# A change to a kernel

A Trainium2 kernel in raw Bass. Each change is traced through the code before it is run; then its result is given, and at the end why.

## The inputs

From the reference program:

~~~python
D_MODEL = 1024
BATCH = 1
SEQ = 512
DEPTH = 2
GRID_W = 64
CTX_LEN = 256
N_MIXERS = 2
GQA_HEADS = 16
GQA_KV_HEADS = 4
GQA_GROUP = GQA_HEADS // GQA_KV_HEADS
GQA_HEAD_DIM = D_MODEL // GQA_HEADS
MLA_HEADS = 16
MLA_Q_RANK = (3 * D_MODEL) // 8
MLA_KV_RANK = D_MODEL // 4
MLA_NOPE_DIM = 64
MLA_ROPE_DIM = 32
MLA_V_DIM = 64
FFN_HIDDEN = 4 * D_MODEL
ROPE_THETA = 10000.0
Q_BLOCK = 128
NORM_EPS = 1e-6
DEEPNORM_ALPHA = (2.0 * DEPTH) ** 0.25
DEEPNORM_BETA = (8.0 * DEPTH) ** -0.25
DEPTH_2 = 1
GLA_HEADS = 4
GLA_DK = D_MODEL // 16
GLA_DV = D_MODEL // 8
GLA_RANK = 16
GLA_GATE_NORM = 16.0
ML_HEADS = 4
ML_DK = D_MODEL // 16
ML_DV = D_MODEL // 8
ML_CONV = 4
S5_GROUP = 16
S5_WIDTH = D_MODEL // 2
S5_GROUPS = S5_WIDTH // S5_GROUP
S5_STATE = 64
S5_DT_MIN = 0.001
S5_DT_MAX = 0.1
CHUNK = 64
FFN_HIDDEN_2 = ((8 * D_MODEL + 767) // 768) * 256
N_BRANCH = 3
RMS_EPS = 1e-6
IN_DIM = sum(IN_SIZES)
_drawn_inputs = setup_inputs
def setup_inputs(seed=0):
    out = dict(first_inputs(seed))
    for name, value in second_inputs(seed + 1).items():
        if name != "x":
            out[name + "_2"] = value
    return out
def setup_inputs(seed=0):
    import zlib
    import numpy as np
    out = dict(_drawn_inputs(seed))
    spreads = {}
    factors = {'gqa_q_norm': 8.0,
     'gqa_k_norm': 8.0,
     'mla_q_norm': 8.0,
     'mla_kv_norm': 8.0,
     'ml_conv_b_2': 2.891,
     'ml_i_b_2': 5.979,
     's5_lam_re_2': 200.0,
     's5_glu_b_2': 38.403,
     'branch_gate_b_2': 8.0,
     's5_lam_im_2': 34.496,
     's5_log_step_2': 44.32,
     's5_b_re_2': 48.704,
     's5_b_im_2': 45.248,
     's5_c_re_2': 45.128,
     's5_c_im_2': 47.688}
    for name, (base, spread) in spreads.items():
        noise = np.random.default_rng([zlib.crc32(name.encode()), seed]).standard_normal(out[name].shape)
        drawn = base * np.exp(spread * noise) if base else spread * noise
        out[name] = jnp.asarray(drawn.astype(out[name].dtype))
    for name, factor in factors.items():
        out[name] = (out[name] * factor).astype(out[name].dtype)
    return out
~~~

## The kernel

This version passes the check below. Parts that the changes do not touch are left out, as marked.

~~~python
import itertools
from contextlib import ExitStack
import numpy as np
import concourse.bass as bass
from concourse import mybir
F32 = mybir.dt.float32
I8 = mybir.dt.uint8
BF = mybir.dt.bfloat16
I32 = mybir.dt.int32
ALU = mybir.AluOpType
ACT = mybir.ActivationFunctionType
AX = mybir.AxisListType
# ... lines 13 to 20 left out
class Done:
    counting = True
    def __init__(self, sem, by=1):
        self.sem, self.by, self.at = sem, by, {}
        self.again()
# ... lines 26 to 45 left out
def rope_tables(rot, copies, pad):
# ... lines 47 to 51 left out
    for pos in (row, col):
        ang = (pos[:, None] * inv[None, :]).astype(np.float32).T
# ... lines 54 to 99 left out
def build(nc, a, out):
    ctx = ExitStack()
    with ctx:
        dones = []
        def done(name, by=1):
            dones.append(Done(ctx.enter_context(nc.semaphore(name)), by))
# ... lines 106 to 118 left out
        def sb(name, shape, dt=F32):
            return ctx.enter_context(nc.sbuf_tensor(name, shape, dt))
# ... lines 121 to 125 left out
        GT = sb("GT", [128, 4, 512])
# ... lines 127 to 130 left out
        STATS = sb("STAT", [128, 1280])
# ... lines 132 to 134 left out
        PS = ctx.enter_context(nc.psum_tensor("PS", [128, 8, 512], F32))
# ... lines 136 to 160 left out
        rings = {"dense": singles(*range(6)), "five": singles(*range(5)), "small": singles(6, 7), "side": singles(7), "side5": singles(5),
                 "S": [(0, 1), (2, 3)], "T": singles(4, 5), "T3": singles(4, 5, 7), "O": singles(6), "O2": singles(7), "columns": singles(0), "first": singles(2, 3), "x": singles(4, 5, 6, 7),
                 "last": singles(*range(8)), "mix": singles(*range(5)), "mix0": singles(0), "mix2": singles(0, 1), "mixs": singles(1, 2, 3, 4), "mixh": singles(3, 1, 2, 0), "mix4": singles(4), "mix3": singles(2, 3, 4), "s5": singles(5, 6), "s5y": singles(7)}
        turn_of, used_by, bank_of = {}, {}, {}
        def bank(e, ring, name):
            i = turn_of.get(ring, 0)
            turn_of[ring] = i + 1
            place = rings[ring][i % len(rings[ring])]
            for b in place:
                old = ("free", used_by.get(b))
                for reader in (ac, dv):
                    if old in reader.at:
                        reader.wait_ge(e, old)
                used_by[b] = name
            bank_of[name] = place[0]
            return bank_of[name]
# ... lines 177 to 266 left out
        def sums(e, tag, src, units, nks, rhs, segs, then=None, whole=False, ring="dense", first=0, front=None):
            for i, (c0, nc_, ms) in enumerate(units):
# ... lines 269 to 271 left out
                for c, nk in enumerate(nks):
# ... lines 273 to 275 left out
                    for key, off, M in ms:
                        for s in segs:
                            if k0 == 0:
                                banks[key, s] = bank(e, ring, (tag, key, s))
# ... lines 280 to 363 left out
        def setup_sp(e):
# ... lines 365 to 381 left out
            e.dma_start(EB[:, 0:1024].rearrange("p (a n) -> p a n", n=512), a["k_turn"][0:2].rearrange("a p n -> p a n")).then_inc(at_turn[0].sem, at_turn[0].mark("gqa"))
        def setup_act(e):
            for t in range(6):
                src = a["x"][0, t * 128:(t + 1) * 128, :] if t < 4 else a["ctx"][0, (t - 4) * 128:(t - 3) * 128, :]
# ... lines 386 to 458 left out
        def ada_pe(e, name, t, ring="side"):
# ... lines 460 to 462 left out
            if k == 0:
                bank(e, ring, (name, "sums", g))
# ... lines 465 to 474 left out
        def ada_turn_pe(e, name, g, ring="side"):
            bank(e, ring, ("turned", name, g))
# ... lines 477 to 519 left out
        def beside_sum(stage, n):
# ... lines 521 to 523 left out
            unit, r = divmod(n, sums)
            name, t = ts[unit * per + per - 1] if unit * per < len(ts) else (None, 0)
            return ts[unit * per + r] if name and r < per else None, (name, t // 8) if r == per and t % 8 == 7 else None
# ... lines 527 to 565 left out
        def summed_pe(e, r, ring):
            bank(e, ring, ("summed", r))
# ... lines 568 to 574 left out
        def round_turn_pe(e, r, ring):
            bank(e, ring, ("round turned", r))
# ... lines 577 to 723 left out
        def qkv_pe(e):
# ... lines 725 to 770 left out
            linear(e, "qkv", a["gqa_w_qkv"][0], QKV, [8], h_in, (0, 1), then, ring="five", first=1, front=front)
# ... lines 772 to 827 left out
                pe.wait_ge(e, ("head", u))
                e.activation(sq, ps(bank_of["head", u], n), LN, bias=epsc, scale=1.0 / 64).then_inc(ac.sem, ac.mark(("free", ("head", u))))
                ac.wait_ge(e)
                e.activation(sq, sq, EXP, scale=-0.5).then_inc(ac.sem, ac.mark(("rstd", u)))
            def third(u):
                key, s = QU[u]
                raw, sq, n = qkv_bufs(u)
                dv.wait_ge(e, ("turned", u))
                if key < 8:
                    e.activation(q_halves(u)[0], raw, COPY).then_inc(ac.sem, ac.mark(("q0", u)))
                    return
                mk = key - 8
                e.activation(k_at(2 * mk, s, LO)[0], raw[LO], COPY).then_inc(ac.sem, ac.mark())
                e.activation(k_at(2 * mk + 1, s, HI)[0], raw[HI], COPY).then_inc(ac.sem, ac.mark(("k0", u)))
            def v(j):
                pe.wait_ge(e, ("v", j))
                e.activation(VH[0][:, j, :, 0:64], ps(bank_of["v", j], 256).rearrange("p (h n) -> p h n", n=64), COPY).then_inc(ac.sem, ac.mark(("v0", j)))
            qkv_steps(first, second, third, v, beside)
        def qkv_dve(e):
            def first(u):
                key, s = QU[u]
                raw, sq, n = qkv_bufs(u)
                if u > 5:
                    old = QU[u - 6][0]
                    (po if old < 8 else dv).wait_ge(e, ("q low" if old < 8 else "k", u - 6))
                ac.wait_ge(e, ("sq", u))
                e.tensor_scalar(raw, ps(bank_of["qkv", key, s], n), qg if key < 8 else kg, 0.125 if key < 8 else 1.0, MUL, MUL).then_inc(dv.sem, dv.mark(("raw", u), ("free", ("qkv", key, s))))
            def beside(u):
                if u % 4 == 1 and u < NQ:
                    low_halves(e, next_tiles("qkv", QU[u][0] // 2))
                if u == 17:
                    ada_dve(e, "ada0", 1)
            def second(u):
                raw, sq, n = qkv_bufs(u)
                ac.wait_ge(e, ("rstd", u))
                dv.wait_ge(e, ("raw", u))
                e.tensor_tensor(raw, raw, sq, MUL).then_inc(dv.sem, dv.mark(("normed", u), *([("turned", u)] if QU[u][1] else [])))
            def third(u):
                key, s = QU[u]
                raw, sq, n = qkv_bufs(u)
                if s == 0:
                    if u == 0:
                        at_turn[0].wait_ge(e, "gqa")
                    pe.wait_ge(e, ("swap", u))
                    dv.wait_ge(e, ("normed", u))
                    e.tensor_tensor(sq, ps(bank_of["swap", u], n), TURN[:, 1, :], MUL).then_inc(dv.sem, dv.mark(("free", ("swap", u))))
                    po.wait_ge(e, ("cos", u))
                    dv.wait_ge(e)
                    e.tensor_tensor(raw, raw, sq, ADD).then_inc(dv.sem, dv.mark(("turned", u)))
                if key < 8:
                    return
                mk = key - 8
                ac.wait_ge(e, ("k0", u))
                dv.wait_ge(e, ("turned", u))
                e.tensor_tensor(k_at(2 * mk, s, LO)[1], raw[LO], k_at(2 * mk, s, LO)[0], SUB).then_inc(dv.sem, dv.mark())
                e.tensor_tensor(k_at(2 * mk + 1, s, HI)[1], raw[HI], k_at(2 * mk + 1, s, HI)[0], SUB).then_inc(dv.sem, dv.mark())
                dv.wait_ge(e)
                for h in range(2):
                    e.tensor_copy(k_at(2 * mk, s, HI)[h], k_at(2 * mk, s, LO)[h]).then_inc(dv.sem, dv.mark())
                    e.tensor_copy(k_at(2 * mk + 1, s, LO)[h], k_at(2 * mk + 1, s, HI)[h]).then_inc(dv.sem, dv.mark(("k", u)))
            def v(j):
                ac.wait_ge(e, ("v0", j))
                e.tensor_tensor(VH[1][:, j, :, 0:64], ps(bank_of["v", j], 256).rearrange("p (h n) -> p h n", n=64), VH[0][:, j, :, 0:64], SUB).then_inc(dv.sem, dv.mark(("vv", j), ("free", ("v", j))))
            qkv_steps(first, second, third, v, beside)
        def qkv_pool(e):
            pe.wait_ge(e, ("ada0", "sums", 0))
            e.memset(VH[0][:, :, :, 64:65], 1.0).then_inc(po.sem, po.mark())
            e.memset(VH[1][:, :, :, 64:65], 0.0).then_inc(po.sem, po.mark("v ones"))
            at_turn[0].wait_ge(e, "gqa")
            for u in range(NQ):
                key, s = QU[u]
                raw, sq, n = qkv_bufs(u)
                if s == 0:
                    pe.wait_ge(e, ("swap", u))
                    e.tensor_tensor(raw, raw, TURN[:, 0, :], MUL).then_inc(po.sem, po.mark(("cos", u)))
                if key < 8:
                    ac.wait_ge(e, ("q0", u))
                    e.tensor_tensor(q_halves(u)[1], raw, q_halves(u)[0], SUB).then_inc(po.sem, po.mark(("q low", u)))
        class Pass:
            def __init__(self, tag, qtiles, keys, OT, q, k, v, O, sums, stacked):
# ... lines 908 to 913 stand in the diff
                g, i = divmod(r, 4 * self.nq)
                return 4 * g + i % 4, i // 4
            def sums(self, r, n=1):
                o = self.sums0 + r % 8
                return SM[:, o:o + n]
            def O_at(self, g):
                return at(("O", self.tag, g), 4 * self.width).rearrange("p (h n) -> p h n", n=self.width)
            def out(self, g):
                h, j = self.unit(4 * g)
                o = self.qtiles[j] * 128
                return [H[:, i, h // 2:h // 2 + 2, o:o + 128] for i in range(2)]
        class Attention:
            def __init__(self, tag, order, P, PT):
                self.tag, self.order, self.P, self.PT = tag, order, P, PT
                self.n = len(order)
                self.steps = self.n + 7
            def scores_at(self, u):
                return at(("S", self.tag, u), self.order[u][0].keys[1])
            def p(self, u):
                return self.P[u % 3][:, 0:self.order[u][0].keys[1]]
            def pt(self, u, i):
                a_, b_ = self.order[u][0].parts[i]
                return [self.PT[u % 3][:, j, a_:b_, :] for j in range(2)]
            def turned_at(self, u, i):
                a_, b_ = self.order[u][0].parts[i]
                return at(("T", self.tag, u, i), (b_ - a_) * 128).rearrange("p (k n) -> p k n", n=128)
            def largest(self, u):
                return SM[:, 684 + u % 4:685 + u % 4]
            def last_part(self, u):
                return len(self.order[u][0].parts) - 1
            def group_at(self, u):
                if 0 <= u < self.n and self.order[u][1] % 4 == 3:
                    A, r = self.order[u]
                    return A, r // 4
        def attention_pe(e, Q):
            t = Q.tag
            def scores(u):
                A, r = Q.order[u]
                h, j = A.unit(r)
                q, k = A.q(e, h, A.qtiles[j]), A.k(e, h)
                bank(e, "S", ("S", t, u))
                k0, n = A.keys
                for c0, c1 in [(0, 512), (512, n)] if n > 512 else [(0, n)]:
                    o, x = at(("S", t, u), c1 - c0, c0), [x[:, k0 + c0:k0 + c1] for x in k]
                    if A.stacked:
                        e.matmul(o, q, x[0], start=True, stop=False)
                        m = e.matmul(o, q, x[1], start=False, stop=True)
                    else:
                        m = mm3(e, o, q, x, True, True)
                m.then_inc(pe.sem, pe.mark(("S", t, u)))
            def turn(u):
# ... lines 965 to 971 stand in the diff
            def weigh(u):
                A, r = Q.order[u]
                h, j = A.unit(r)
                if r % 4 == 0:
                    bank(e, A.O, ("O", A.tag, r // 4))
                o = at(("O", A.tag, r // 4), A.width, A.width * (r % 4))
                dv.wait_ge(e, ("low", t, u))
                for k in range(A.nk):
# ... lines 980 to 986 stand in the diff
                m.then_inc(pe.sem, pe.mark(("OT", A.tag, g)))
            for i in range(Q.steps):
                if i < Q.n:
                    scores(i)
                if 0 <= i - 2 < Q.n:
                    turn(i - 2)
                if 0 <= i - 3 < Q.n:
                    weigh(i - 3)
                if whole := Q.group_at(i - 6):
                    out_turn(*whole)
        QUARTERS = {6 + 4 * q: q for q in range(4)}
        def attention_act(e, Q, done):
            t = Q.tag
            def exponent(u):
                A, r = Q.order[u]
                if u > 2:
                    pe.wait_ge(e, ("T", t, u - 3, Q.last_part(u - 3)))
                dv.wait_ge(e, ("max", t, u))
                if A.stacked:
                    e.activation(Q.p(u), Q.scores_at(u), EXP, bias=Q.largest(u)).then_inc(ac.sem, ac.mark(("exp", t, u), ("free", ("S", t, u))))
                    return
                if r > 7:
                    dv.wait_ge(e, ("out", A.tag, r // 4 - 2))
                e.activation(Q.p(u), Q.scores_at(u), EXP, bias=Q.largest(u), accum_out=A.sums(r)).then_inc(ac.sem, ac.mark(("exp", t, u), ("free", ("S", t, u))))
            def high(u):
                for i in range(len(Q.order[u][0].parts)):
                    if u > 2:
                        pe.wait_ge(e, ("W", t, u - 3))
                    pe.wait_ge(e, ("T", t, u, i))
                    e.activation(Q.pt(u, i)[0], Q.turned_at(u, i), COPY).then_inc(ac.sem, ac.mark(("high", t, u, i)))
            def out_high(A, g):
                pe.wait_ge(e, ("OT", A.tag, g))
                e.activation(A.out(g)[0], at(("OT", A.tag, g), 256).rearrange("p (k n) -> p k n", n=128), COPY).then_inc(ac.sem, ac.mark(("out high", A.tag, g)))
            for i in range(Q.steps):
                if 0 <= i - 1 < Q.n:
                    exponent(i - 1)
                if 0 <= i - 2 < Q.n:
                    high(i - 2)
                if i in QUARTERS:
                    pe.wait_ge(e, done)
                    high_quarter(e, QUARTERS[i])
                if whole := Q.group_at(i - 6):
                    out_high(*whole)
        def attention_dve(e, Q):
            t = Q.tag
            def divide(u, A, g):
                sums = A.sums(4 * g, 4)
                ac.wait_ge(e, ("exp", t, u))
                if A.stacked:
                    pe.wait_ge(e, ("O", A.tag, g))
                    e.reciprocal(sums, A.O_at(g)[:, :, 64]).then_inc(dv.sem, dv.mark())
                else:
                    e.reciprocal(sums, sums).then_inc(dv.sem, dv.mark())
                    pe.wait_ge(e, ("O", A.tag, g))
                if g > 1:
                    pe.wait_ge(e, ("OT", A.tag, g - 2))
                dv.wait_ge(e)
                e.tensor_tensor(A.OT[g % 2].rearrange("p (h n) -> p h n", n=64), A.O_at(g)[:, :, 0:64], sums.unsqueeze(2).to_broadcast([128, 4, 64]), MUL).then_inc(dv.sem, dv.mark(("out", A.tag, g), ("free", ("O", A.tag, g))))
            def largest(u):
                if u > 3:
                    ac.wait_ge(e, ("exp", t, u - 4))
                pe.wait_ge(e, ("S", t, u))
                e.tensor_reduce(Q.largest(u), Q.scores_at(u), AX.X, MAX, negate=True).then_inc(dv.sem, dv.mark(("max", t, u)))
            def low(u):
                for i in range(len(Q.order[u][0].parts)):
                    hi, lo = Q.pt(u, i)
                    ac.wait_ge(e, ("high", t, u, i))
                    e.tensor_tensor(lo, Q.turned_at(u, i), hi, SUB).then_inc(dv.sem, dv.mark(("low", t, u), ("free", ("T", t, u, i))))
            def out_low(A, g):
                hi, lo = A.out(g)
                ac.wait_ge(e, ("out high", A.tag, g))
                e.tensor_tensor(lo, at(("OT", A.tag, g), 256).rearrange("p (k n) -> p k n", n=128), hi, SUB).then_inc(dv.sem, dv.mark(("o", A.tag, g), ("free", ("OT", A.tag, g))))
            for i in range(Q.steps):
                if whole := Q.group_at(i - 4):
                    divide(i - 4, *whole)
                if i < Q.n:
                    largest(i)
                if 0 <= i - 2 < Q.n:
                    low(i - 2)
                if i in QUARTERS:
                    low_quarter(e, QUARTERS[i])
                if whole := Q.group_at(i - 6):
                    out_low(*whole)
        GP = [arena(13848 + i * 768, 768) for i in range(3)]
        GPT = [arena2(9216 + i * 768, 6, 128) for i in range(3)]
        GOT = [arena(16152 + i * 256, 256) for i in range(4)]
        def gqa_q(e, h, j):
            u = QU.index((h // 2, 0 if j < 4 else 1))
            at_q[u % 6].wait_ge(e, ("q", u))
            return q_[:, h % 2, h // 2, j * 128:(j + 1) * 128]
        def gqa_k(e, h):
            i = 8 + h // 8
            dv.wait_ge(e, ("k", QU.index((i, 0))), ("k", QU.index((i, 1))))
            return [k_[:, i, h // 4, :] for i in range(2)]
        def gqa_v(base):
            def v(e, k, h):
                dv.wait_ge(e, ("vv", base + k))
                po.wait_ge(e, "v ones")
                return [VH[i][:, base + k, h // 4, :] for i in range(2)]
# ... lines 1086 to 1092 stand in the diff
        def of_tokens(buf, s):
            return buf[:, SEG[s][0]:SEG[s][0] + SEG[s][1]]
        def shift_at(s):
            return of_tokens(STATS, s)
        factor_at = shift_at
        def part_sums_at(s):
            return of_tokens(EB, s)
        mean_at = part_sums_at
        QUARTER = [GT[:, i // 2, 256 * (i % 2):256 * (i % 2) + 256] for i in range(8)]
        NORMED = [QUARTER[i] for i in (0, 1, 6, 7)]
        def square_at(f, s, segs):
            if f > 5:
                return QUARTER[2 * PARTS[segs].index(s) + f - 6]
            return GT[:, f % 4 if len(segs) == 1 else 2 * s + f % 2, 0:SEG[s][1]]
        def xs_name(tag, f, p):
            return ("xs", tag, f, p if f > 5 else SEG_OF[p])
        SUMS_OF = [mat["head64"], mat["swap64"]]
        def halves_dve(e):
            pe.wait_ge(e, ("head", NQ - 1), *[("swap", u) for u in range(NQ) if QU[u][1] == 0])
            for m, r, v in ((0, LO, 1.0), (0, HI, 0.0), (1, LO, 0.0), (1, HI, 1.0)):
                e.memset(SUMS_OF[m][r, :], v).then_inc(dv.sem, dv.mark("halves"))
        def out_sums_pe(e, tag, src, nks, rhs, segs, ring="dense"):
            P, ns = PARTS[segs], len(segs)
            n_ = iter(range(6 * ns + 2 * len(P)))
            def shift(s):
                b = bank(e, ring, ("shift", tag, s))
                dv.wait_ge(e, ("gated", tag, 0, s))
                e.matmul(ps(b, SEG[s][1]), mat["mean"], seg(X, 0, s), start=True, stop=True).then_inc(pe.sem, pe.mark(("shift", tag, s)))
            def two_tiles(i, s):
                if i == 0:
                    bank(e, "small", ("two", tag, s))
                b, n = bank_of["two", tag, s], SEG[s][1]
                dv.wait_ge(e, ("xs", tag, 2 * i + 1, s))
                ac.wait_ge(e, ("sq", tag, 2 * i + 1, s))
                for j, x in enumerate([seg(X, 2 * i, s), seg(X, 2 * i + 1, s), square_at(2 * i, s, segs), square_at(2 * i + 1, s, segs)]):
                    m = e.matmul(ps(b, n, slice(32 * j, 32 * j + 32)), mat["mean"][:, 0:32], x, start=i == 0, stop=i == 2)
                m.then_inc(pe.sem, pe.mark(("two", tag, i, s)))
            def late(p):
                bank(e, "small", ("mean", tag, p))
                bank(e, ring, ("mean square", tag, p))
                dv.wait_ge(e, "halves")
                ac.wait_ge(e, ("part sums", tag, SEG_OF[p]))
                e.matmul(at(("mean", tag, p), 256), SUMS_OF[0], part_sums_at(p), start=True, stop=False)
                dv.wait_ge(e, ("xs", tag, 6, p))
                e.matmul(at(("mean", tag, p), 256), mat["mean"], seg(X, 6, p), start=False, stop=False)
                e.matmul(at(("mean square", tag, p), 256), SUMS_OF[1], part_sums_at(p), start=True, stop=False)
                ac.wait_ge(e, ("sq", tag, 6, p))
                e.matmul(at(("mean square", tag, p), 256), mat["mean"], square_at(6, p, segs), start=False, stop=False).then_inc(pe.sem, pe.mark(("late", tag, p)))
            def final(p):
                dv.wait_ge(e, ("xs", tag, 7, p))
                e.matmul(at(("mean", tag, p), 256), mat["mean"], seg(X, 7, p), start=False, stop=True).then_inc(pe.sem, pe.mark(("mean", tag, p)))
                ac.wait_ge(e, ("sq", tag, 7, p))
                e.matmul(at(("mean square", tag, p), 256), mat["mean"], square_at(7, p, segs), start=False, stop=True).then_inc(pe.sem, pe.mark(("mean square", tag, p)))
            def then(e, f, s):
                n = next(n_)
                beside_pe(e, tag, n)
                if n - 1 in range(ns):
                    shift(n - 1)
                for i in range(2):
                    if n - 2 - (2 * i + 1) * ns in range(ns):
                        two_tiles(i, n - 2 - (2 * i + 1) * ns)
            linear(e, tag, src, OUT[:3], nks, rhs, segs, then, ring=ring, front=lambda e, i, c: weighed_pe(e, tag, (i, c)))
            c0, nc_, ms = OUT[3]
            k0, kt = 0, sum(nks)
            for c, nk in enumerate(nks):
                w, hi, lo = tile(e, (tag, 3, c), src[k0 * 128:(k0 + nk) * 128, c0:c0 + nc_], nk, nc_)
                weighed_pe(e, tag, (3, c))
                for i, p in enumerate(P):
                    for key, off, M in ms:
                        if k0 == 0:
                            bank(e, ring, (tag, key, p))
                        for k in range(nk):
                            m = mm3(e, ps(bank_of[tag, key, p], 256), (hi[:, k, off:off + M], lo[:, k, off:off + M]), rhs(e, k0 + k, p), k0 + k == 0, k0 + k == kt - 1)
                        names = [(tag, key, p)] if k0 + nk == kt else []
                        if (key, p) == (7, P[-1]):
                            names.append(("w", w))
                        if names:
                            m.then_inc(pe.sem, pe.mark(*names))
                        if k0 + nk < kt:
                            continue
# ... lines 1173 to 1179 left out
        def first_sums_pe(e, tag, src, unit, segs, before, beside, ring="dense"):
            c0, nc_, ms = unit
            w, hi, lo = tile(e, (tag, 0, 0), src[:, c0:c0 + nc_], 8, nc_)
            beside()
            for p in PARTS[segs]:
                s = SEG_OF[p]
                o = 256 if p == 3 else 0
                if p != 3:
                    for key, _, _ in ms:
                        bank(e, ring, (tag, key, s))
# ... lines 1190 to 1195 left out
        def out_sums_act(e, tag, nks, segs, mod, following, old):
            P, last = PARTS[segs], len(nks) - 1
# ... lines 1198 to 1225 left out
            square(6, P[0])
            part_sums(0)
            square(7, P[0])
            if len(segs) > 1:
                part_sums(1)
            for n in range(6 * len(segs), 6 * len(segs) + 2 * len(P)):
# ... lines 1232 to 1234 left out
            for i, p in enumerate(P):
# ... lines 1236 to 1242 left out
                if p != P[-1]:
                    square(6, P[i + 1])
                for f in range(8):
                    if mod:
                        high(f, p)
                    if f == 2 and p != P[-1]:
                        square(7, P[i + 1])
                        high_halves(e, next_tiles(tag, 3, last))
                    if f == 3 and p == P[-1] and following:
# ... lines 1252 to 1254 left out
        def out_sums_dve(e, tag, nks, segs, i, j, x_by, ln, mod, following):
            P, last = PARTS[segs], len(nks) - 1
# ... lines 1257 to 1280 left out
            def scaled(f, p):
                m = 8 * P.index(p) + f
                ac.wait_ge(e, ("factor", tag, p))
                dv.wait_ge(e, ("centred", tag, f, p))
                if mod:
                    if m > 3:
                        dv.wait_ge(e, ("h", tag, (m - 4) % 8, P[(m - 4) // 8]))
# ... lines 1288 to 1323 left out
            gate(6, P[0])
            gate(7, P[0])
            if tag != "wo0":
                low_halves(e, next_tiles(tag, 3, last))
            for n, p in enumerate(P):
                after = P[n + 1] if p != P[-1] else None
# ... lines 1330 to 1336 left out
                if tag == "wo0" and n == 0:
                    for n_ in range(6 * ns, 6 * ns + 2 * len(P)):
# ... lines 1339 to 1567 left out
        MPT = [arena2(20480 + i * 768, 6, 128) for i in range(3)]
        MOT = [arena(22784 + i * 256, 256) for i in range(2)]
        MP = [GT[:, :, :].rearrange("p a b -> p (a b)")[:, i * 768:(i + 1) * 768] for i in range(2)] + [STATS[:, 0:768]]
# ... lines 1571 to 1595 left out
        def mla_in_pe(e):
# ... lines 1597 to 1611 left out
            pe.at["h read: mla"] = pe.n
# ... lines 1613 to 1649 left out
        def mla_in_dve(e):
# ... lines 1651 to 1663 left out
            at_turn[1].wait_ge(e, "mla")
# ... lines 1665 to 1671 left out
        def mla_in_pool(e):
            at_table.wait_ge(e, ("table", 15))
            dv.wait_ge(e, ("centred", "w20", 7, 1))
            e.dma_start(TURN, a["k_turn"][2:4].rearrange("a p n -> p a n")).then_inc(at_turn[1].sem, at_turn[1].mark("mla"))
            dv.wait_ge(e, ("h", "w20", 7, 1))
            zeros_pool(e, AR[:, 0:12288], 384)
            at_turn[1].wait_ge(e, "mla")
# ... lines 1679 to 1775 left out
                    next(kn)
            assert next(kn, "none") == "none"
        def heads_act(e):
            for i, m, s in groups(QN, (0,)):
                high_halves(e, next_tiles("qn", i))
                pe.wait_ge(e, ("qn", m, 0))
                for h in (2 * m, 2 * m + 1):
                    r = own_rows(h)[0]
                    e.activation(qT[r, 0, h, :], ps(bank_of["qn", m, 0], 512, r), COPY, scale=96.0 ** -0.5).then_inc(ac.sem, ac.mark(("mq0", h)))
            for m in range(4):
                high_halves(e, next_tiles("qpe", 0))
                rope_act(e, "qpe", m)
                if m in (1, 2):
                    rope_act2(e, "qpe", m - 1)
            def k_high(i, m, s):
                pe.wait_ge(e, ("kn", m, s))
                for h in (2 * m, 2 * m + 1):
                    r = own_rows(h)[0]
                    e.activation(kT[r, 0, h, SEG[s][0]:SEG[s][0] + SEG[s][1]], ps(bank_of["kn", m, s], SEG[s][1], r), COPY).then_inc(ac.sem, ac.mark(("mk0", h, s)))
            high_halves(e, through("uv"))
            for n in range(FRONT):
                k_high(*KU[n])
                if n == 0:
                    rope_act2(e, "qpe", 2)
            for n, (j, b) in enumerate(UV):
                v = v_at(j, 0, b)
                pe.wait_ge(e, ("uv", j, b))
                if j > 3:
                    po.wait_ge(e, ("cos32", "qpe", 3))
                e.activation(v, as_v(v, ps(bank_of["uv", j, b])), COPY).then_inc(ac.sem, ac.mark(("mv0", j, b)))
                if n == 0:
                    rope_act2(e, "qpe", 3)
                for k in beside_uv(n):
                    k_high(*k)
                if n == 1:
                    high_halves(e, through("kn", 1))
        def as_v(v, x):
            return x.rearrange("p (f h n) -> p f h n", f=2, n=64) if len(v.shape) == 4 else x.rearrange("p (h n) -> p h n", n=64)
        def heads_dve(e):
            for i, m, s in groups(QN, (0,)):
                low_halves(e, next_tiles("qn", i))
                for h in (2 * m, 2 * m + 1):
                    r = own_rows(h)[0]
                    ac.wait_ge(e, ("mq0", h))
                    e.scalar_tensor_tensor(out=qT[r, 1, h, :], in0=ps(bank_of["qn", m, 0], 512, r), scalar=96.0 ** -0.5, in1=qT[r, 0, h, :], op0=MUL, op1=SUB).then_inc(dv.sem, dv.mark(("mq", h), ("free", ("qn", m, 0))))
            for m in range(3):
                low_halves(e, next_tiles("qpe", 0))
                rope_dve(e, "qpe", m)
                if m == 2:
                    low_halves(e, through("uv"))
                rope_dve2(e, "qpe", m)
            def k_low(i, m, s):
                for h in (2 * m, 2 * m + 1):
                    r = own_rows(h)[0]
                    k = [kT[r, x, h, SEG[s][0]:SEG[s][0] + SEG[s][1]] for x in range(2)]
                    ac.wait_ge(e, ("mk0", h, s))
                    e.tensor_tensor(k[1], ps(bank_of["kn", m, s], SEG[s][1], r), k[0], SUB).then_inc(dv.sem, dv.mark(("mk", h, s), ("free", ("kn", m, s))))
            for n in range(FRONT):
                k_low(*KU[n])
            for n, (j, b) in enumerate(UV):
                v = v_at(j, 1, b)
                ac.wait_ge(e, ("mv0", j, b))
                e.tensor_tensor(v, as_v(v, ps(bank_of["uv", j, b])), v_at(j, 0, b), SUB).then_inc(dv.sem, dv.mark(("mv", j, b), ("free", ("uv", j, b))))
                if n == 0:
                    rope_dve(e, "qpe", 3)
                    rope_dve2(e, "qpe", 3)
                for k in beside_uv(n):
                    k_low(*k)
                if n == 1:
                    low_halves(e, through("kn", 1))
        def mla_q(e, h, j):
            at_qpe[h // 4].wait_ge(e, "qpe")
            po.wait_ge(e, "zeros")
            dv.wait_ge(e, ("mq", h))
            return [qT[:, i, h, j * 128:(j + 1) * 128] for i in range(2)]
        def mla_k(e, h):
            at_kpe.wait_ge(e, "kpe")
            dv.wait_ge(e, ("mk", h, 0), ("mk", h, 1))
            return [kT[:, i, h, :] for i in range(2)]
        def mla_v(e, k, h):
            dv.wait_ge(e, ("mv", k, h // 8))
            return [v_of(k, i, h) for i in range(2)]
        LAYER2 = Pass("mla", [0, 1, 2, 3], (0, 768), MOT, mla_q, mla_k, mla_v, "O", 688, False)
        MLA = Attention("mla", [(LAYER2, r) for r in range(64)], MP, MPT)
        def mla_pe(e):
            heads_pe(e)
            attention_pe(e, MLA)
        def mla_act(e):
            heads_act(e)
            for m in range(4):
                at_qpe[m].wait_ge(e, "qpe")
            dv.wait_ge(e, ("mv", 5, 1))
            attention_act(e, MLA, ("uv", 5, 1))
        def mla_dve(e):
            heads_dve(e)
            attention_dve(e, MLA)
        def mla_pool(e):
            for m in range(4):
                rope_pool(e, "qpe", m)
            dv.wait_ge(e, ("cb", 4, 1))
            zeros_pool(e, AR[:, 12288:20480], 256)
        def wo1_pe(e):
            out_sums_pe(e, "wo1", a["mla_w_o"][0], [8], o_of([LAYER2]), (0,))
        HP = [H[:, i // 8, i % 8, 512:768].bitcast(F32) for i in range(16)]
        XX = [X[:, f, 512:768] for f in range(8)]
        RI, RF, RG = slice(0, 4), slice(32, 36), slice(64, 80)
        gqk, gv = arena(0, 4, 512), arena(2048, 4, 512)
        mqk, mv = arena(4096, 4, 516), arena(6160, 4, 516)
        su = arena(8224, 4, 512)
        SO = arena(10272, 4, 768)
        cum, EX = arena(14352, 1024), arena(15376, 1024)
        QKL = [arena(16400, 1024), arena(17424, 1024)]
        SD = arena(18448, 4, 512)
        SDD = arena(18448, 4, 640)[:, :, 0:128]
        TM = [arena(20496 + i * 512, 512) for i in range(3)] + [GT[:, i, :] for i in range(1, 4)]
        GA = GT[RG, 0, :]
        ST = [arena(22032 + i * 512, 512) for i in range(4)]
        MSK = AR[:, 24080:24336].bitcast(I8).rearrange("p (l n) -> p l n", n=128)
        A2 = XX[3][RG, :]
        GQ, GK = arena(0, 1024), arena(1024, 1024)
        OG = gqk
        GATE = SIL[:, :, :, :].rearrange("p a f n -> p (a f n)")
        AV, MMv, EMv, FV = GATE[RI, :], STAT[1][RI, :], GT[RI, 0, :], GATE[RF, :]
        MCS = [arena(14352, 512), arena(14864, 512), arena(16400, 512), arena(16912, 512)]
        MEX = arena(17424, 512)
        OGb = [arena2(m * 512, 512) for m in range(4)]
        OMb = [arena2(12304 + m * 512, 512) for m in range(4)]
        YS = [arena2(6160 + m * 512, 512) for m in range(4)]
        YH = [arena2(4096 + m * 512, 512) for m in range(4)]
        PART = [2048, 2560, 3072, 3584, 18448, 18960, 19472, 19984]
        part = [arena(o, 512) for o in PART]
        MG = [arena2(o, 512) for o in PART]
        BT = [arena(14352 + m * 512, 512) for m in range(8)]
        MY_ = [arena(o + m * 512, 512) for o in (0, 4096) for m in range(4)]
        WIN = a["w_in_2"][0]
        gcol = col("gcol", 32)
        acol, ecol = gcol[:, 0:16], gcol[:, 16:32]
        rcol = col("rcol", 4)
        def blk(fs, buf, i):
            return buf[fs[i // 2]][:, 128 * (i % 2):128 * (i % 2) + 128]
        def sel(h):
            return XX[h // 2][0:4, 128 * (h % 2):128 * (h % 2) + 128]
        def each(gen):
            return lambda: next(gen, None)
        def rms_mod_pe(e, tag, T, parts=(0,)):
            for i, p in enumerate(parts):
                b = bank(e, "small", ("ms", tag, p))
                for f in range(8):
                    ac.wait_ge(e, ("msq", tag, f, p))
                    n = SEG[p][1]
                    e.matmul(ps(b, n), mat["ones"], T[(8 * i + f) % len(T)][:, 0:n], start=f == 0, stop=f == 7).then_inc(pe.sem, pe.mark(("ms", tag, 8 * i + f)))
        def rms_mod_act(e, tag, T, j, x_from, parts=(0,), bias=None):
            for i, p in enumerate(parts):
                for f in range(8):
                    m, n = 8 * i + f, SEG[p][1]
                    if m >= len(T):
                        pe.wait_ge(e, ("ms", tag, m - len(T)))
                    for q, name in x_from(f, p):
                        q.wait_ge(e, name)
                    if bias is None:
                        e.activation(T[m % len(T)][:, 0:n], seg(X, f, p), SQUARE).then_inc(ac.sem, ac.mark(("msq", tag, f, p)))
                    else:
                        e.activation(T[m % len(T)][:, 0:n], seg(X, f, p), SQUARE, bias=bias[:, f:f + 1]).then_inc(ac.sem, ac.mark(("msq", tag, f, p)))
            for i, p in enumerate(parts):
                pe.wait_ge(e, ("ms", tag, 8 * i + 7))
                e.activation(of_tokens(STAT[0], p), ps(bank_of["ms", tag, p], SEG[p][1]), LN, bias=epsc, scale=1.0 / 1024).then_inc(ac.sem, ac.mark(("free", ("ms", tag, p))))
                ac.wait_ge(e)
                e.activation(of_tokens(STAT[0], p), of_tokens(STAT[0], p), EXP, scale=-0.5).then_inc(ac.sem, ac.mark(("rstd", tag)))
            for f in range(8):
                dv.wait_ge(e, ("hx", tag, f))
                e.activation(hseg(f, 0)[0], T[f % len(T)], IDENT, bias=MOD2[:, 3 * j * 8 + f:3 * j * 8 + f + 1]).then_inc(ac.sem, ac.mark(("h0", tag, f)))
        def rms_mod_dve(e, tag, T, w, j):
# ... lines 1948 to 1952 left out
            def scale(f):
                if f >= len(T):
                    dv.wait_ge(e, ("h", tag, f - len(T), 0))
                e.scalar_tensor_tensor(out=T[f % len(T)], in0=seg(X, f, 0), scalar=G[:, f:f + 1], in1=STAT[0], op0=MUL, op1=MUL).then_inc(dv.sem, dv.mark(("hx", tag, f)))
            scale(0)
            for f in range(8):
# ... lines 1959 to 1963 left out
                e.scalar_tensor_tensor(out=h1, in0=T[f % len(T)], scalar=MOD2[:, 3 * j * 8 + f:3 * j * 8 + f + 1], in1=h0, op0=ADD, op1=SUB).then_inc(dv.sem, dv.mark(("h", tag, f, 0)))
# ... lines 1965 to 2293 left out
        def token_major_pe(e, tag, c, src, then, ring="mix"):
            w, hi, lo = tile(e, (tag, c, 0), src, 8, 256)
            for j in range(4):
                b = bank(e, ring, (tag, c, j))
# ... lines 2298 to 2312 left out
        def z_sums(e, bi, mps, ring):
            for mp in mps:
                ms = [(2 * mp + j, 128 * j, 128) for j in range(2)]
                yield from sums(e, f"z{bi}{mp}", WIN, [(3608 + bi * 1024 + mp * 256, 256, ms)], [8], h_of("mix"), (0,), ring=ring)
        def p_sums(e, bi, mps):
# ... lines 2318 to 2321 left out
            for mp in mps:
                ms = [(2 * mp + j, 128 * j, 128) for j in range(2)]
                yield from sums(e, f"p{bi}{mp}", W, [(mp * 256, 256, ms)], [4], rhs, (0,), ring="mix")
        def mix_sums(e, tag, ring="mix"):
            return sums(e, tag, WIN, MIX_S[tag], [8], h_of("mix"), (0,), ring=ring)
# ... lines 2327 to 2367 left out
        def ogs_pe(e, hd, ring="mix3"):
            b = bank(e, ring, ("ogs", hd))
# ... lines 2370 to 3177 left out
        def tensor(e):
            start_pe(e)
            qkv_pe(e)
            attention_pe(e, GQA)
            out_sums_pe(e, "wo0", a["gqa_w_o"][0], [8], o_of([LATENT, CONTEXT]), (0, 1), "five")
# ... lines 3183 to 3189 left out
        def scalar(e):
# ... lines 3191 to 3193 left out
            attention_act(e, GQA, ("v", 5))
# ... lines 3195 to 3204 left out
        def vector(e):
# ... lines 3206 to 3209 left out
            attention_dve(e, GQA)
# ... lines 3211 to 3259 left out
INS = ["x", "c", "ctx", "c_ctx", "w_ada", "b_ada", "ln_g", "ln_b", "mlp_w1", "mlp_w2", "gqa_w_qkv", "gqa_q_norm",
# ... lines 3261 to 3283 left out
~~~

## The check

Each version is built for the chip and then run in the instruction-level simulator with its race detector on. The run must end, and the outputs must be finite and agree with the reference within bounds. A version can fail by a data race, a semaphore race, a deadlock, NaN or inf, wrong values, a read of memory that it has not written, or a refusal by the build. The simulator fills memory that was never written with NaN and refuses most reads of bytes that still belong to an earlier tile. The race detector takes semaphore waits and drains, with what follows from them, as order. Queue order serves between TensorE's matmuls and transposes, except in the row-tile case below; on another engine it does not order a compute instruction's write after an earlier compute instruction's read, whatever the distance. It also counts as data races, when nothing orders them, two engines on one PSUM bank and 32-partition quadrant, reads included; two matmuls from different row tiles of one tiling mode into one bank and quadrant; and two Pool instructions in which different Q7 cores both read or both write the same 16 partitions, the cores being counted from each operand's start partition. A wait on an engine's compute instruction covers its earlier compute instructions. Most reads of SBUF or PSUM bytes last written under another tensor's name are refused, padding included.

## Change 1, to the kernel above

~~~diff
--- before.py
+++ after.py
@@ -908,6 +908,7 @@
                 self.tag, self.qtiles, self.keys, self.OT = tag, qtiles, keys, OT
                 self.q, self.k, self.v, self.O, self.sums0 = q, k, v, O, sums
                 self.stacked, self.width = stacked, 65 if stacked else 64
+                self.ring = "T" if O == "O2" else "T3"
                 self.nq, self.nk = len(qtiles), keys[1] // 128
                 self.parts = [(0, 3), (3, 6)] if self.nk == 6 else [(0, self.nk)]
             def unit(self, r):
@@ -965,7 +966,7 @@
                 A, _ = Q.order[u]
                 ac.wait_ge(e, ("exp", t, u))
                 for i, (a_, b_) in enumerate(A.parts):
-                    bank(e, "T", ("T", t, u, i))
+                    bank(e, A.ring, ("T", t, u, i))
                     for k in range(a_, b_):
                         m = e.transpose(at(("T", t, u, i), 128, (k - a_) * 128), Q.p(u)[:, k * 128:(k + 1) * 128], ident)
                     m.then_inc(pe.sem, pe.mark(("T", t, u, i)))
@@ -980,7 +981,7 @@
                     m = mm3(e, o, [Q.PT[u % 3][:, i, k, :] for i in range(2)], A.v(e, k, h), k == 0, k == A.nk - 1)
                 m.then_inc(pe.sem, pe.mark(("W", t, u), *([("O", A.tag, r // 4)] if r % 4 == 3 else [])))
             def out_turn(A, g):
-                bank(e, "T", ("OT", A.tag, g))
+                bank(e, A.ring, ("OT", A.tag, g))
                 dv.wait_ge(e, ("out", A.tag, g))
                 for k in range(2):
                     m = e.transpose(at(("OT", A.tag, g), 128, k * 128), A.OT[g % 2][:, k * 128:(k + 1) * 128], ident)
@@ -1086,7 +1087,7 @@
             return v
         LATENT = Pass("lat", [0, 1, 2, 3], (0, 768), GOT[0:2], gqa_q, gqa_k, gqa_v(0), "O", 688, True)
         CONTEXT = Pass("ctx", [4, 5], (512, 256), GOT[2:4], gqa_q, gqa_k, gqa_v(4), "O2", 696, True)
-        GQA = Attention("gqa", [unit for r in range(32) for unit in ((LATENT, 2 * r), (LATENT, 2 * r + 1), (CONTEXT, r))], GP, GPT)
+        GQA = Attention("gqa", [(LATENT, r) for r in range(64)] + [(CONTEXT, r) for r in range(32)], GP, GPT)
         OUT = columns_of(0, 8)
         PARTS = {(0, 1): (2, 3, 1), (0,): (2, 3)}
         SEG_OF = {0: 0, 1: 1, 2: 0, 3: 0}
~~~

### Trace

1. The diff, in order.
 - `Pass.__init__` gains `self.ring`: "T" when `O == "O2"`, else "T3". LATENT and LAYER2 get "T3" (banks 4, 5, 7); CONTEXT gets "T" (banks 4, 5).
 - `turn` takes its PSUM bank from `A.ring`.
 - `out_turn` takes its bank from `A.ring`.
 - `GQA` order changes from lat, lat, ctx interleaved to 64 LATENT units, then 32 CONTEXT units. Units 0..63 are latent, 64..95 context; `Q.n` stays 96.

2. `self.ring` and the ring table. "T3" is `singles(4, 5, 7)`, "O" is bank 6, "O2" is bank 7, and "S" is banks 0 to 3. Bank 7 is therefore shared by latent turns and CONTEXT's O group. `bank` follows physical banks: `old = ("free", used_by.get(b))`, then a wait on each reader whose `at` holds that mark. Nothing overwrites a bank early; the open question is whether a wait can point forward.

3. Latent trips, `turn`. `nk` = 6, so `parts` has two entries and each unit takes two T3 turns. Unit 0 (step 2) takes banks 4 and 5; unit 1 (step 3) takes 7 and 4, the latter waiting on `("free", ("T","gqa",0,0))`. That mark comes from `low(0)` at vector step 2, which needs only `high(0)` and the step-2 transposes. No forward wait.

4. Latent O groups, one bank. Group g+1 opens at `weigh(4g+4)`, PE step 4g+7, and waits for `("free", ("O","lat",g))`. That is marked in `divide` at vector step 4g+7, the first thing in that step. It needs `("O","lat",g)` from PE step 4g+6 and `("OT","lat",g-2)` from step 4g+1. Both are earlier on PE, so this closes.
 The `sums` write of group g follows the read of group g-2: PE's O g had to wait for the division of g-1, and `pe.wait_ge(e, ("O", A.tag, g))` stands before the stacked reciprocal.

5. Latent to context handover. Step 66 turns unit 64, on "T". Step 67 runs `weigh(64)`: `r % 4 == 0`, so `bank(e, "O2", ("O","ctx",0))` takes bank 7 after the previous latent turn there is freed by `low`, no later than `low(63)` at vector step 65. From then on `used_by[7]` is `("O","ctx",0)`.
 Latent work is still pending: `out_turn(LATENT, 15)` belongs to unit 63 and runs when `i - 6` = 63, at step 69, still on T3. Which bank does it get?

6. Count of T3 calls before step 69. Latent turns: 64 × 2 = 128. Latent `out_turn` for g = 0..14: 15, the last for unit 59 at step 65. Total 143, so the new call has i = 143. 143 = 3 × 47 + 2, and `rings["T3"][2]` is bank 7. Context turns use the separate "T" counter and do not shift this. The printed lines show no earlier T3 user; left-out lines could hold one.

7. What that call waits for. `used_by[7]` is `("O","ctx",0)`, so PE at step 69 waits for `("free", ("O","ctx",0))`. The only printed mark is in `divide`, for the group ending at unit 67 (r = 3), at vector step 71. It first runs `pe.wait_ge(e, ("O", A.tag, g))`. PE marks `("O","ctx",0)` in `weigh(67)`, when `r % 4 == 3`, at step 70.
 Within step 69 PE does `scores(69)`, `turn(67)`, `weigh(66)`, then `out_turn`. `weigh(67)` lies behind the blocked wait in the same queue. The cycle is PE step 69 → vector division of context group 0 → PE step 70.

8. Could the wait be skipped? `if old in reader.at` depends on marks being known ahead. The kernel already waits on marks of other engines' programs, and `Done` has `counting = True`, which points to a counting pass before emission. Its body is left out. The mark is recorded whenever the vector program has been counted. Were the wait absent, the transposes would overwrite sums of context group 0 in bank 7 that are not yet divided, which is also a fault.

9. Remaining places. The context P, PT and `largest` slots rotate by u and wait on u-3 or u-4, independent of the pass. `LATENT` and `CONTEXT` have separate OT and sums buffers (688.. and 696..). `gqa_q` for context names unit `(h // 2, 1)` of data already made. MLA has a single pass: bank 7 serves only its turns, with O in bank 6, so no open O group sits behind its T3 calls. The six QUARTERS-style steps are unchanged: `QUARTERS` still fires at 6, 10, 14, 18.
 Correction to that count: `QUARTERS` has four entries, not six; nothing rests on it.

10. Weighing. The handover is the only fault found, and it is independent of timing: the last latent out-turn asks for bank 7 while context group 0 is half accumulated there, and its release depends on a later matmul of the same queue. The rest depends on the T3 counter starting at 0 for attention and on the counting pass of step 8. The forecast is a deadlock with TensorE stopped at step 69 of the GQA attention.

Verdict before the run: it deadlocks (chance of passing: 5 in 100).

### Result

The version deadlocked.

~~~text
DeadlockException: Deadlock detected!
simulate(): machine quiescent with 76 timeline(s) still parked — deadlock:
  core 0 I-17915: parked on SemWait { wait: SyncWait { sync_type: semaphore, id: 100, ant_name: Some("pe_done"), wait_mode: sem_ge_imm, wait_value: Some(372), wait_reg: None }, receive_overhead_ns: 8 }
  core 0 I-21301: parked on SemWait { wait: SyncWait { sync_type: semaphore, id: 101, ant_name: Some("act_done"), wait_mode: sem_ge_imm, wait_value: Some(353), wait_reg: None }, receive_overhead_ns: 7 }
[cut]
~~~

## Trying a fix

Step 7 found this cycle. Probably `pe_done` 372 is ScalarE in `out_high(LATENT, 15)`, and `act_done` 353 VectorE in the following `out_low`, stopping before step 71; bases are left out and the message is cut. Out-turns must avoid bank 7: "T" also suits `LAYER2`.

~~~diff
--- before.py
+++ after.py
@@ -982,5 +982,5 @@
                 m.then_inc(pe.sem, pe.mark(("W", t, u), *([("O", A.tag, r // 4)] if r % 4 == 3 else [])))
             def out_turn(A, g):
-                bank(e, A.ring, ("OT", A.tag, g))
+                bank(e, "T", ("OT", A.tag, g))
                 dv.wait_ge(e, ("out", A.tag, g))
                 for k in range(2):
~~~

Latent turns keep three banks and end at step 65, so nothing asks for bank 7 while a context group is open there. The out-turn at step 69 waits only for an older turn's `low`. Two counters now share banks 4 and 5, but a same-step turn is released by `low` before `out_low`, so no wait points forward. Left-out users of bank 7 before the MLA pass remain the main risk. Chance of passing: 85 in 100.

The patched version passed the check.

The pass bears out step 7's cycle: the one line that differs keeps the transposes of group 15 off bank 7. The patched version was not run on a chip. The patch cures the fault and gives up the third bank for out-turns, in `LAYER2` too. "Out-turns must avoid bank 7" is too strong: only group 15's out-turn finds a context group open there. The try's "waits only for an older turn's `low`" leaves out the wait for `("out", "lat", 15)`, which `divide` marks at vector step 67; that wait does not point forward either. Naming the parked engines and the bank 7 risk rested on left-out lines.

## Why change 1 failed

The rule comes from the code: `bank` makes TensorE wait for the `("free", ...)` mark of the bank's last user, and a queue cannot pass its own wait. In the first kernel turns and out-turns used only banks 4 and 5, which kept bank 7 for CONTEXT's O groups.

A chip would hang too: the Trainium skill on debugging hangs names unsatisfiable semaphore waits as a cause (not run).

The trace in hindsight. The forecast was right and by the real cause: steps 5 to 7 decided it. Step 7's "It first runs `pe.wait_ge(e, ("O", A.tag, g))`" is literally false: `divide` starts with `ac.wait_ge(e, ("exp", t, u))`. Step 9's "six QUARTERS-style steps" is false: four, as it corrected itself. Step 9's "bank 7 serves only its turns" is false too: in change 1 the out-turns of `LAYER2` also draw on "T3". The outcome depends on none of these. Two doubts rested on left-out lines: a counting pass in `Done` (step 8) and no earlier T3 user (step 6). The deadlock fits both assumptions, though the message prints neither. The patched version still has context O groups in bank 7, but no out-turn asks for it.

To carry over. When a ring gains a bank that another stage holds as an accumulator, or the unit order changes, list the calls, delayed ones included, that can ask for the bank while the accumulator is open. Check that the release each call waits for needs nothing later in the queue that waits.
